# A change to a kernel

A Trainium2 kernel in Tile. Each change is traced through the code before it is run; then its result is given, and at the end why.

## The inputs

From the reference program:

~~~python
D_MODEL = 2048
BATCH = 1
SEQ = 256
DEPTH = 1
N_META = 16
D_MIX = 2 * D_MODEL
D_CONV = D_MIX // 2
CONV_GROUPS = 16
SHORT_CONV_W = 3
D_SSM = D_MIX - D_CONV
SSM_HEAD_DIM = 64
SSM_HEADS = D_SSM // SSM_HEAD_DIM
SSM_GROUPS = 8
SSM_HEADS_PER_GROUP = SSM_HEADS // SSM_GROUPS
SSM_STATE = 128
SSM_CONV_W = 4
CHUNK = 128
SSD_FRONT_PAD = CHUNK - N_META
D_XBC = D_SSM + 2 * SSM_GROUPS * SSM_STATE
D_IN_PROJ = 3 * D_CONV + D_SSM + D_XBC + SSM_HEADS
D_FF = 4 * D_MODEL
EPS = 1e-6
DT_MIN = 1e-3
DT_MAX = 1e-1
kernel_name = "hymba_shortconv_ssd_hybrid_layer"
_first_inputs = setup_inputs
_narrow_inputs = setup_inputs
~~~

The reference program's inputs, by name, type and shape:

~~~text
x: float32 [1, 256, 2048]
meta_tokens: float32 [16, 2048]
w_in: float32 [1, 2048, 12320]
short_conv_w: float32 [1, 3, 2048]
conv_norm_g: float32 [1, 2048]
ssm_conv_w: float32 [1, 4, 4096]
ssm_conv_b: float32 [1, 4096]
dt_bias: float32 [1, 32]
a_log: float32 [1, 32]
d_skip: float32 [1, 32]
ssm_norm_g: float32 [1, 2048]
w_out: float32 [1, 4096, 2048]
pre_mix_g: float32 [1, 2048]
post_mix_g: float32 [1, 2048]
pre_mlp_g: float32 [1, 2048]
post_mlp_g: float32 [1, 2048]
w_ff1: float32 [1, 2048, 8192]
w_ff2: float32 [1, 8192, 2048]
~~~

## The kernel

This version passes the check below.

~~~python
from contextlib import ExitStack
import numpy as np
import concourse.bass as bass
import concourse.tile as tile
from concourse import mybir
from concourse._compat import with_exitstack
F32 = mybir.dt.float32
F32R = mybir.dt.float32r
BF16 = mybir.dt.bfloat16
AF = mybir.ActivationFunctionType
ALU = mybir.AluOpType
AX = mybir.AxisListType
P = 128
D = 2048
SEQ = 256
META = 16
T = SEQ + META
KD = D // P
DFF = 4 * D
NFF = DFF // P
NCONV = 16
NGRP = 8
EPS = 1e-6
O_B, O_C, O_V, O_Z, O_X = 0, 2048, 4096, 6144, 8192
O_SB, O_SC, O_DT = 10240, 11264, 12288
V_G0, V_G2, V_GCN, V_GSN, V_SCW, V_CW, V_CB, V_DSK, V_DTB, V_AL = (
    0, 16, 32, 48, 64, 112, 240, 272, 288, 289)
NV = 290
C_ID, C_MASK, C_REP, C_SEL, C_M4, C_OZ, C_HOT, C_NS = (
    0, 128, 256, 384, 392, 396, 397, 403)
NCST = 787
def bc(ap, axis, shape):
    return ap.unsqueeze(axis).broadcast_to(shape)
@with_exitstack
def hymba_layer(ctx: ExitStack, tc: tile.TileContext, ht, x, meta, vec, cst, g1, g3,
                w_in, w_out, w_ff1, w_ff2, out):
    nc = tc.nc
    PSUM = bass.MemoryType.PSUM
    mm = nc.tensor.matmul
    tr = nc.tensor.transpose
    stt = nc.vector.scalar_tensor_tensor
    ts = nc.vector.tensor_scalar
    mul = nc.vector.tensor_mul
    act = nc.scalar.activation
    const = ctx.enter_context(tc.tile_pool(name="const", bufs=1))
    ring = ctx.enter_context(tc.tile_pool(name="ring", bufs=3))
    yctx = ctx.enter_context(ExitStack())
    nrm = yctx.enter_context(tc.tile_pool(name="nrm", bufs=1, side="right"))
    pm = ctx.enter_context(tc.tile_pool(name="pm", bufs=4, space=PSUM))
    pa = ctx.enter_context(tc.tile_pool(name="pa", bufs=3, space=PSUM))
    pn = ctx.enter_context(tc.tile_pool(name="pn", bufs=1, space=PSUM))
    def banks(i):
        if i % 2 == 0:
            return [pm.tile([P, 512], F32, tag="mm", name="mm") for _ in range(4)]
        return ([pa.tile([P, 512], F32, tag="aux", name="mm") for _ in range(3)]
                + [pn.tile([P, 512], F32, tag="n", name="mm")])
    def auxbank():
        return pa.tile([P, 512], F32, tag="aux", name="aux")
    def rsqrt(r, v, t):
        act(t, v, AF.Sqrt)
        nc.vector.reciprocal(r, t)
        stt(t, r, -0.5, v, op0=ALU.mult, op1=ALU.mult)
        mul(t, t, r)
        stt(r, t, 1.5, r, op0=ALU.add, op1=ALU.mult)
    aux, clock = [], [0]
    def later(delay, fn):
        aux.append((clock[0] + delay, fn))
    def chain(steps):
        if steps:
            (delay, fn), rest = steps[0], steps[1:]
            def run():
                fn()
                chain(rest)
            later(delay, run)
    def pump():
        clock[0] += 1
        due = [a for a in aux if a[0] <= clock[0]]
        if due:
            first = min(due, key=lambda a: a[0])
            aux.remove(first)
            first[1]()
    def drain():
        while aux:
            pump()
    def kp(w, k0, nk, c0, n):
        return w[k0 * P:(k0 + nk) * P, c0:c0 + n].rearrange("(k p) n -> p k n", p=P)
    groups = []
    for q in range(4):
        conv, ssm = [("c", q), ("v", q), ("b", q)], [("s", 2 * q), ("s", 2 * q + 1)]
        groups += [("z", q)] + (conv + ssm if q == 0 else ssm + conv)
    pieces = []
    for kind, i in groups:
        for j in range(4):
            if kind == "s":
                segs = [(0, O_X + 256 * i, 256), (256, O_SB + P * i, P), (384, O_SC + P * i, P)]
            else:
                base = {"z": O_Z, "c": O_C, "v": O_V, "b": O_B}[kind]
                segs = [(0, base + 512 * i, 512)]
            pieces.append((4, [(d, d + n, kp(w_in, 4 * j, 4, c, n)) for d, c, n in segs]))
    k_out = [2 * (8 * half + 2 * q + i) for q in range(4) for half in range(2) for i in range(2)]
    k_ff = list(range(0, NFF, 2))
    base_out = len(pieces)
    pieces += [(2, [(0, 1024, kp(w_out, k, 2, 1024 * h, 1024))]) for h in range(2) for k in k_out]
    base_ff1 = len(pieces)
    pieces += [(4, [(0, 512, kp(w_ff1, 4 * j, 4, 512 * n, 512))]) for n in range(16) for j in range(4)]
    base_ff2 = len(pieces)
    pieces += [(2, [(0, 1024, kp(w_ff2, k, 2, 1024 * h, 1024))]) for h in range(2) for k in k_ff]
    parts = {}
    def fetch(i):
        nk = pieces[i][0]
        got = []
        for t, d, n in (("raw", F32, 3), ("wh", F32R, 3), ("wl", F32R, 2)):
            more = t == "wl" and i >= base_out and i % 3 == 2
            tile_ = (wl3 if more else ring).tile([P, 2048], d, tag=t, name=t, bufs=1 if more else n)
            got.append(tile_.rearrange("p (k n) -> p k n", k=nk))
        return got
    def rows_in(i, raw, ks):
        for lo, hi, src in pieces[i][1]:
            nc.sync.dma_start(raw[:, ks, lo:hi], src[:, ks])
    def halve(raw, wh, wl, ks):
        nc.scalar.copy(wh[:, ks], raw[:, ks])
        nc.vector.tensor_sub(wl[:, ks], raw[:, ks], wh[:, ks])
    def load(i):
        if i >= len(pieces) or i in parts:
            return
        nk = pieces[i][0]
        raw, wh, wl = fetch(i)
        rows_in(i, raw, slice(0, nk))
        step = 1 if base_ff1 < i < base_ff1 + 3 else nk // 2
        for k in range(0, nk, step):
            halve(raw, wh, wl, slice(k, k + step))
        parts[i] = (wh, wl)
    def piece(i):
        for d in range(3):
            load(i + d)
        return parts[i]
    vec_sb = const.tile([P, NV], F32, name="vec_sb")
    cst_sb = const.tile([P, NCST], F32, name="cst_sb")
    ident = cst_sb[:, C_ID:C_ID + P]
    ones = const.tile([P, P], F32, name="ones")
    nc.vector.memset(ones, 1.0)
    nsel = nrm.tile([P, 6, 64], F32R, name="nsel")
    hot = nrm.tile([P, 6, P], F32R, name="hot")
    rhl = nrm.tile([P, SEQ], F32R, name="rhl")
    def vcol(i):
        return vec_sb[:, i:i + 1]
    ybuf = yctx.enter_context(tc.tile_pool(name="ybuf", bufs=1, side="right"))
    yt = [ybuf.tile([P, 2, SEQ], F32, tag=f"y{i}", name=f"y{i}") for i in range(16)]
    def scratch(tag, dtype=F32):
        t = nrm.tile([P, 2, SEQ], dtype, tag=tag, name=tag)
        return t.rearrange("p a b -> p (a b)")
    quarters = {}
    def sumsq(q, y2, rows):
        sq, sqh, sql = scratch("sq"), scratch("sqh", F32R), scratch("sql", F32R)
        act(sq, y2.rearrange("p a b -> p (a b)"), AF.Square)
        nc.scalar.copy(sqh, sq)
        nc.vector.tensor_sub(sql, sq, sqh)
        def products():
            if q not in quarters:
                quarters[q] = [pn.tile([P, 512], F32, tag="n", name="nps"), 0]
            ps, n = quarters[q]
            for t in range(2):
                for s_ in (sqh, sql):
                    mm(ps[:64, :SEQ], lhsT=nsel[:, rows[t]], rhs=s_[:, t * SEQ:(t + 1) * SEQ],
                       start=(n == 0), stop=(n == 15))
                    n += 1
            quarters[q][1] = n
            if n == 16:
                norm_rows(q)
                chain([(8 if i == 0 else 1, lambda i=i: norm_apply(q, i)) for i in range(4)])
        later(5, products)
    def norm_rows(q):
        ps = quarters[q][0]
        v = scratch("nv")[:64, :SEQ]
        rt = scratch("nr")[:64]
        r, t = rt[:, :SEQ], rt[:, SEQ:]
        ts(v, ps[:64, :SEQ], EPS, None, op0=ALU.add)
        rsqrt(r, v, t)
        nc.vector.tensor_copy(rhl[:64], r)
        nc.vector.tensor_sub(rhl[32:64], r[32:64], rhl[32:64])
    def norm_apply(q, i):
        rb = auxbank()
        if i < 2:
            y2, gcol, slots = yt[2 * q + i], V_GCN + 4 * q + 2 * i, (2 * i, 2 * i + 1)
        else:
            y2, gcol, slots = yt[8 + 2 * q + i - 2], V_GSN + 4 * q + 2 * (i - 2), (2 + i,)
        for n, slot in enumerate(slots):
            mm(rb[:, n * SEQ:(n + 1) * SEQ], lhsT=hot[:, slot], rhs=rhl, start=True, stop=True)
        for t in range(2):
            n = t if i < 2 else 0
            stt(y2[:, t], y2[:, t], vcol(gcol + t), rb[:, n * SEQ:(n + 1) * SEQ],
                op0=ALU.mult, op1=ALU.mult)
    with ExitStack() as p1:
        xp = p1.enter_context(tc.tile_pool(name="xp", bufs=1, side="right"))
        sp = p1.enter_context(tc.tile_pool(name="sp", bufs=1))
        XH = [xp.tile([P, T], F32R, name=f"XH{k}") for k in range(KD)]
        XL = [xp.tile([P, T], F32R, name=f"XL{k}") for k in range(KD)]
        R0 = xp.tile([P, T], F32, name="R0")
        R0sq = xp.tile([P, T], F32, name="R0sq")
        dtt = xp.tile([P, 4, 32], F32, name="dtt")
        hlx = xp.tile([P, 2, P], F32, name="hlx")
        ah = xp.tile([P, 2, 4, P], F32R, name="ah")
        idb = xp.tile([P, P], BF16, name="idb")
        mkb = xp.tile([P, 4, P], BF16, name="mkb")
        xs0 = sp.tile([P, 2, T], F32, tag="xs", name="hs0", bufs=2)
        hs = [xs0[:, 0], xs0[:, 1]] + [yt[k].rearrange("p a b -> p (a b)")[:, :T] for k in range(2, KD)]
        wdt = sp.tile([P, 2, 256], F32, tag="xd", name="wdt").rearrange("p a b -> p (a b)")
        warm = xp.tile([P, 1], F32, name="warm")
        act(warm, ones[:, 0:1], AF.Square)
        nc.sync.dma_start(vec_sb, vec)
        nc.gpsimd.dma_start(cst_sb, cst)
        nc.gpsimd.dma_start(wdt.rearrange("p (k n) -> p k n", k=KD), kp(w_in, 0, KD, O_DT, 32))
        rq = xp.tile([P, 3, 3], F32, name="rq")
        def split_input(k):
            if k % 4 == 0:
                first.append(fetch(k // 4))
                parts[k // 4] = first[-1][1:]
            one = slice(k % 4, k % 4 + 1)
            nc.sync.dma_start(hs[k], ht[k * P:(k + 1) * P, :])
            rows_in(k // 4, first[-1][0], one)
            halve(*first[-1], one)
            act(XH[k], hs[k], AF.Copy, scale=vcol(V_G0 + k))
            stt(XL[k], hs[k], vcol(V_G0 + k), XH[k].bitcast(F32), op0=ALU.mult, op1=ALU.subtract)
        first = []
        def norm_input(k):
            xg = sp.tile([P, T], F32, tag="acc", name="xg", bufs=3)
            stt(xg, hs[k], vcol(V_G0 + k), R0, op0=ALU.mult, op1=ALU.mult)
            nc.scalar.copy(XH[k], xg)
            nc.vector.tensor_sub(XL[k], xg, XH[k])
        def input_norms():
            v, r, t = rq[:, 0], rq[:, 1], rq[:, 2]
            nc.vector.memset(v, 0.0)
            for i, (src, n) in enumerate(((meta, META), (x[:P], P), (x[P:], P))):
                xn = ring.tile([P, 2048], F32, tag="raw", name="xn")[:n]
                nc.sync.dma_start(xn, src)
                act(xn, xn, AF.Square, accum_out=v[:n, i:i + 1])
            ts(v, v, 1.0 / D, EPS, op0=ALU.mult, op1=ALU.add)
            rsqrt(r, v, t)
            dg = sp.tile([P, T], F32, tag="th", name="dg", bufs=2)
            ps = auxbank()
            for i, (lo, n) in enumerate(((0, META), (META, P), (META + P, P))):
                ts(dg[:n, lo:lo + n], ident[:n, :n], r[:n, i:i + 1], None, op0=ALU.mult)
                mm(ps[:, lo:lo + n], lhsT=ones[:n], rhs=dg[:n, lo:lo + n], start=True, stop=True)
            nc.scalar.copy(R0, ps[:, :T])
            act(R0sq, R0, AF.Square)
        def small(tag, dtype=F32):
            if tag not in ("e", "d", "sts"):
                return scratch(tag, dtype)
            shape = [P, 2, 256] if tag == "sts" else [P, 4, P]
            t = sp.tile(shape, dtype, tag=tag, name="dt_" + tag, bufs=1 if tag == "sts" else 2)
            return t.rearrange("p a b -> p (a b)")
        dts = {}
        def dt_proj():
            wdh = small("sqh", F32R)
            wdl = small("sql", F32R)
            nc.scalar.copy(wdh, wdt)
            nc.vector.tensor_sub(wdl, wdt, wdh)
            dp = auxbank()
            for k in range(KD):
                ks = slice(32 * k, 32 * (k + 1))
                mm(dp[:32, :T], lhsT=wdh[:, ks], rhs=XH[k], start=(k == 0), stop=False)
                mm(dp[:32, :T], lhsT=wdh[:, ks], rhs=XL[k], start=False, stop=False)
                mm(dp[:32, :T], lhsT=wdl[:, ks], rhs=XH[k], start=False, stop=(k == KD - 1))
            dv = small("sts")[:32, :T]
            mul(dv, dp[:32, :T], R0[:32])
            ts(dv, dv, vec_sb[:32, V_DTB:V_DTB + 1], None, op0=ALU.add)
            dts["dv"] = dv
        def dt_softplus(step):
            if step == 0:
                dts.update(zip(("e", "s", "q", "p", "dt"),
                               (small(n)[:32, :T] for n in ("sq", "nv", "nr", "e", "d"))))
            v, e, s_, q_, p_, dt_ = (dts[n] for n in ("dv", "e", "s", "q", "p", "dt"))
            if step == 0:
                stt(e, v, -1.0, v, op0=ALU.mult, op1=ALU.max)
                act(e, e, AF.Exp, scale=-1.0)
                ts(q_, e, 2.0, None, op0=ALU.add)
                nc.vector.reciprocal(q_, q_)
            elif step == 1:
                mul(s_, e, q_)
                mul(q_, s_, s_)
                ts(p_, q_, 1.0 / 15.0, None, op0=ALU.mult)
            elif step < 5:
                for n in ((13, 11), (9, 7), (5, 3))[step - 2]:
                    stt(p_, p_, 1.0 / n, q_, op0=ALU.add, op1=ALU.mult)
            else:
                stt(p_, p_, 1.0, s_, op0=ALU.add, op1=ALU.mult)
                ts(v, v, 0.0, None, op0=ALU.max)
                stt(dt_, p_, 2.0, v, op0=ALU.mult, op1=ALU.add)
        def dt_decay():
            dt_ = dts["dt"]
            one1 = small("nr")
            ad, acs = small("sq")[:32, :T], small("nv")
            nc.vector.memset(one1, 1.0)
            nc.vector.memset(acs, 0.0)
            an = sp.tile([32, 1], F32, tag="an", name="an")
            act(an, vec_sb[:32, V_AL:V_AL + 1], AF.Exp)
            ts(ad, dt_, an, -1.0, op0=ALU.mult, op1=ALU.mult)
            for a, b in ((0, META), (META, META + P), (META + P, T)):
                nc.vector.tensor_tensor_scan(acs[:32, a:b], one1[:32, :b - a], ad[:, a:b], 0.0,
                                             op0=ALU.mult, op1=ALU.add)
            dd = small("sts")[:32, :META + P]
            for a, b in ((0, META), (META, META + P)):
                act(dd[:, a:b], acs[:32, a:b], AF.Exp, bias=acs[:32, b - 1:b], scale=-1.0)
            mul(dd, dd, dt_[:, :META + P])
            dts.update(acs=acs, dd=dd)
        def dt_flip():
            dt_, dd = dts["dt"], dts["dd"]
            tq = auxbank()
            tr(tq[:, 0:32], dt_[:, META:META + P], ident[:32, :32])
            tr(tq[:, 32:64], dt_[:, META + P:T], ident[:32, :32])
            tr(tq[:, 64:96], dd[:, META:META + P], ident[:32, :32])
            tr(tq[:META, 96:128], dd[:, :META], ident[:32, :32])
            nc.vector.tensor_copy(dtt[:, 0:3].rearrange("p a b -> p (a b)"), tq[:, 0:96])
            nc.vector.tensor_copy(dtt[:META, 3], tq[:META, 96:128])
        def dt_stack():
            acs = dts["acs"]
            rep = auxbank()
            mm(rep[:, :SEQ], lhsT=cst_sb[:, C_REP:C_REP + P], rhs=acs[:, META:T], start=True, stop=True)
            ahi, alo = small("sqh", F32R)[:, :SEQ], small("sq")[:, :SEQ]
            nc.vector.tensor_copy(ahi, rep[:, :SEQ])
            nc.vector.tensor_sub(alo, rep[:, :SEQ], ahi)
            ahf = ahi.bitcast(F32)
            m4 = cst_sb[:, C_M4:C_M4 + 4]
            nc.vector.memset(hlx[0:64], 1.0)
            for c in range(2):
                cs = slice(P * c, P * (c + 1))
                ts(hlx[64:96, c], ahf[64:96, cs], -1.0, None, op0=ALU.mult)
                ts(hlx[96:128, c], alo[96:128, cs], -1.0, None, op0=ALU.mult)
                for lo, hi, src in ((0, 32, ahf), (32, 64, alo)):
                    mul(ah[lo:hi, c], bc(src[lo:hi, cs], 1, [32, 4, P]),
                                         bc(m4[lo:hi], 2, [32, 4, P]))
                for lo, hi in ((64, 96), (96, 128)):
                    nc.vector.tensor_copy(ah[lo:hi, c], bc(m4[lo:hi], 2, [32, 4, P]))
        def dt_consts():
            nc.vector.tensor_copy(idb, ident)
            nc.vector.tensor_copy(mkb, bc(cst_sb[:, C_MASK:C_MASK + P], 1, [P, 4, P]))
            ts(vec_sb[:, V_CW:V_DSK], vec_sb[:, V_CW:V_DSK], 0.5, None, op0=ALU.mult)
            nc.vector.tensor_copy(nsel.rearrange("p i m -> p (i m)"), cst_sb[:, C_NS:C_NS + 384])
            for i in range(6):
                nc.vector.tensor_copy(hot[:, i], cst_sb[:, C_HOT + i:C_HOT + i + 1].broadcast_to([P, P]))
            nc.vector.memset(rhl.bitcast(F32), 0.0)
        pers = p1.enter_context(tc.tile_pool(name="pers", bufs=1))
        xem, bmt = [], []
        for i in range(2):
            a = pers.tile([P, 256], F32, name=f"xem{i}")
            b = pers.tile([P, P], F32, name=f"bmt{i}")
            nc.gpsimd.memset(a, 0.0)
            nc.gpsimd.memset(b, 0.0)
            xem.append(a)
            bmt.append(b)
        def conv4(ps, ft, width, off, dst):
            n = off + width
            raw = sp.tile([P, T], F32, tag="ev", name="ev", bufs=2)
            nc.scalar.copy(raw[:, :n], ps)
            acc = sp.tile([P, T], F32, tag="acc", name="acc", bufs=3)[:, :width]
            th = sp.tile([P, T], F32, tag="th", name="th", bufs=2)[:, :width]
            act(acc, raw[:, off:n], AF.Identity, scale=vcol(V_CW + 96 + ft), bias=vcol(V_CB + ft))
            for k in (2, 1, 0):
                s = 3 - k
                a0 = max(0, s - off)
                stt(acc[:, a0:], raw[:, off - s + a0:n - s], vcol(V_CW + 32 * k + ft), acc[:, a0:],
                    op0=ALU.mult, op1=ALU.add)
            act(th, acc, AF.Tanh)
            stt(dst, th, 1.0, acc, op0=ALU.add, op1=ALU.mult)
        sz = {}
        def silu2(dst, z):
            th = sp.tile([P, T], F32, tag="th", name="th", bufs=2)
            act(th[:, :SEQ], z, AF.Tanh, scale=0.5)
            stt(dst, th[:, :SEQ], 1.0, z, op0=ALU.add, op1=ALU.mult)
        def first_gate(g, t):
            mul(sz[g][:, t], sz[g][:, t], R0[:, META:])
            silu2(sz[g][:, t], sz[g][:, t])
        def heads(ap):
            return ap.rearrange("p (h d) -> p h d", h=4)
        def ssd(g, xs, bf, cf):
            xe, bm = xem[g % 2], bmt[g % 2]
            sel = cst_sb[:, C_SEL + g:C_SEL + g + 1]
            xd = sp.tile([P, 2, 256], F32, tag="xd", name="xd")
            xe1 = sp.tile([P, 256], F32, tag="xe1", name="xe1")
            b1 = sp.tile([P, P], F32, tag="b1", name="b1")
            cb = sp.tile([P, 2, P], F32, tag="cb", name="cb")
            sts = sp.tile([P, 2, 256], F32, tag="sts", name="sts")
            es, ds = [], []
            got = {}
            def dts_of(i, n):
                return bc(dtt[:n, i, 4 * g:4 * g + 4], 2, [n, 4, 64])
            def flip_x():
                t1 = auxbank()
                for c in range(2):
                    for t in range(2):
                        tr(t1[:, (2 * c + t) * P:(2 * c + t + 1) * P],
                           xs[:, t, META + P * c:META + P * (c + 1)], ident)
                for c in range(2):
                    mul(heads(xd[:, c]), heads(t1[:, c * 256:(c + 1) * 256]), dts_of(c, P))
                mul(heads(xe1), heads(t1[:, 0:256]), dts_of(2, P))
            def flip_b():
                t2 = auxbank()
                for t in range(2):
                    tr(t2[:META, t * P:(t + 1) * P], xs[:, t, :META], ident)
                tr(t2[:META, 256:384], bf[:, :META], ident)
                tr(t2[:, 384:512], bf[:, META:META + P], ident)
                mul(heads(xe[:META]), heads(t2[:META, 0:256]), dts_of(3, META))
                nc.scalar.copy(bm[:META], t2[:META, 256:384])
                nc.scalar.copy(b1, t2[:, 384:512])
            def c_times_b():
                cbp = auxbank()
                for c in range(2):
                    mm(cbp[:, c * P:(c + 1) * P], lhsT=bf[:, META + P * c:META + P * (c + 1)],
                       rhs=cf[:, P * c:P * (c + 1)], start=True, stop=True)
                nc.scalar.copy(cb.rearrange("p a b -> p (a b)"), cbp[:, :256])
                lz = sp.tile([P, P], F32R, tag="lz", name="lz")
                ts(lz, cst_sb[:, C_OZ:C_OZ + 1].broadcast_to([P, P]), sel, None, op0=ALU.mult)
                got["lz"] = lz
            def states():
                s_ = auxbank()
                mm(s_[:, 0:256], lhsT=bm, rhs=xe, start=True, stop=True)
                mm(s_[:, 256:512], lhsT=b1, rhs=xe1, start=True, stop=True)
                nc.scalar.copy(sts[:, 0], s_[:, 0:256])
                mul(heads(sts[:, 1]), heads(sts[:, 0]), got["last"].unsqueeze(2).broadcast_to([P, 4, 64]))
                nc.vector.tensor_add(sts[:, 1], sts[:, 1], s_[:, 256:512])
            def from_start(c):
                def run():
                    pe = auxbank()
                    mm(pe, lhsT=got["lz"], rhs=ah[:, c].rearrange("p r l -> p (r l)"), start=True, stop=True)
                    e = sp.tile([P, 4, P], F32, tag="e", name="e", bufs=2)
                    act(e.rearrange("p r l -> p (r l)"), pe, AF.Exp)
                    es.append(e)
                    lg = sp.tile([P, P], F32R, tag="lg", name="lg", bufs=2)
                    ts(lg, hlx[:, c], sel, None, op0=ALU.mult)
                    got["lg"] = lg
                    if c == 0:
                        got["last"] = sp.tile([P, 4], F32, tag="last", name="last")
                        nc.scalar.copy(got["last"], e[:, :, P - 1])
                    mul(e, e, bc(cf[:, P * c:P * (c + 1)], 1, [P, 4, P]))
                return run
            def within(c):
                def run():
                    pd = auxbank()
                    mm(pd, lhsT=idb, rhs=mkb.rearrange("p r l -> p (r l)"), start=True, stop=False)
                    mm(pd, lhsT=got["lg"], rhs=ah[:, c].rearrange("p r l -> p (r l)"), start=False, stop=True)
                    d_ = sp.tile([P, 4, P], F32, tag="d", name="d_", bufs=2)
                    act(d_.rearrange("p r l -> p (r l)"), pd, AF.Exp)
                    ds.append(d_)
                    mul(d_, d_, bc(cb[:, c], 1, [P, 4, P]))
                return run
            def outputs(c):
                def run():
                    if c == 0:
                        got["y"] = auxbank()
                    yp = got["y"]
                    for t in range(2):
                        cols = slice(t * 256 + c * P, t * 256 + (c + 1) * P)
                        for first in (True, False):
                            for j in range(2):
                                r = 2 * t + j
                                hsl = slice(r * 64, (r + 1) * 64)
                                mm(yp[64 * j:64 * (j + 1), cols],
                                   lhsT=xd[:, c, hsl] if first else sts[:, c, hsl],
                                   rhs=ds[c][:, r] if first else es[c][:, r],
                                   start=first, stop=not first)
                return run
            def gate():
                y2 = yt[8 + g]
                for t in range(2):
                    stt(y2[:, t], xs[:, t, META:], vcol(V_DSK + 2 * g + t),
                        got["y"][:, t * SEQ:(t + 1) * SEQ], op0=ALU.mult, op1=ALU.add)
                stt(y2, sz.pop(g), 0.5, y2, op0=ALU.mult, op1=ALU.mult)
            def norm():
                sumsq(g // 2, yt[8 + g], (4 + g % 2, 4 + g % 2))
            chain([(5, flip_x), (1, flip_b), (1, c_times_b), (1, from_start(0)), (1, within(0)),
                   (1, states), (1, from_start(1)), (1, within(1)), (2, outputs(0)), (1, outputs(1)),
                   (1, gate), (1, norm)])
        def product(o, wh, wl, k, f, kk, lo):
            fs = slice(f * P, (f + 1) * P)
            mm(o, lhsT=wh[:, k, fs], rhs=XH[kk][:, lo:], start=(kk == 0), stop=False)
            mm(o, lhsT=wh[:, k, fs], rhs=XL[kk][:, lo:], start=False, stop=False)
            mm(o, lhsT=wl[:, k, fs], rhs=XH[kk][:, lo:], start=False, stop=(kk == KD - 1))
        t_lo = {"z": META, "b": META, "c": META - 2, "v": META - 2}
        for gi, (kind, idx) in enumerate(groups):
            raw_x = gi < 4
            ps = banks(0)
            if kind == "s":
                xs = sp.tile([P, 2, T], F32, tag="xs", name="xs", bufs=2)
                bf = sp.tile([P, T], F32, tag="bf", name="bf", bufs=2)
                cf = sp.tile([P, SEQ], F32, tag="cf", name="cf", bufs=2)
            elif kind == "z":
                for g in (2 * idx, 2 * idx + 1):
                    sz[g] = sp.tile([P, 2, SEQ], F32, tag="sz", name="sz", bufs=2)
            elif kind == "c":
                cs_t = sp.tile([P, 4, SEQ + 2], F32, tag="cs", name="cs_t")
            for j in range(4):
                if gi == 0:
                    for k in range(4 * (j + (j > 0)), min(4 * j + 8, KD)):
                        split_input(k)
                if gi > 0 or j == 3:
                    for d in range(3):
                        load(4 * gi + j + d)
                if gi == 1 and j == 1:
                    input_norms()
                wh, wl = parts[4 * gi + j]
                if gi == 4:
                    for k in range(4 * j, 4 * j + 4):
                        norm_input(k)
                if gi == 0:
                    for k in range(4):
                        for f in range(4):
                            product(ps[f][:, :SEQ], wh, wl, k, f, 4 * j + k, META)
                for f in range(4):
                    if kind == "s":
                        lo = 0 if f < 3 else META - 4
                    else:
                        lo = t_lo[kind]
                    o = ps[f][:, :T - lo]
                    for k in range(4 if gi else 0):
                        product(o, wh, wl, k, f, 4 * j + k, lo)
                    if j < 3:
                        pump()
                        continue
                    if kind == "s":
                        if f < 2:
                            conv4(o, 2 * idx + f, T, 0, xs[:, f])
                        elif f == 2:
                            conv4(o, 16 + idx, T, 0, bf)
                        else:
                            conv4(o, 24 + idx, SEQ, 4, cf)
                    elif kind == "z":
                        z = sz[2 * idx + f // 2][:, f % 2]
                        if raw_x:
                            nc.scalar.copy(z, o)
                        else:
                            silu2(z, o)
                    elif kind == "c":
                        nc.scalar.copy(cs_t[:, f], o)
                        if raw_x:
                            mul(cs_t[:, f], cs_t[:, f], R0sq[:, META - 2:])
                    elif kind == "v":
                        ft = 4 * idx + f
                        q = sp.tile([P, T], F32, tag="ev", name="q", bufs=2)[:, :SEQ + 2]
                        mul(q, cs_t[:, f], o)
                        yy = yt[2 * idx + f // 2][:, f % 2]
                        act(yy, q[:, 2:], AF.Copy, scale=vcol(V_SCW + 32 + ft))
                        stt(yy, q[:, 1:SEQ + 1], vcol(V_SCW + 16 + ft), yy, op0=ALU.mult, op1=ALU.add)
                        stt(yy, q[:, 0:SEQ], vcol(V_SCW + ft), yy, op0=ALU.mult, op1=ALU.add)
                    else:
                        yy = yt[2 * idx + f // 2][:, f % 2]
                        mul(yy, yy, o)
                        if raw_x:
                            mul(yy, yy, R0[:, META:])
                        if f % 2:
                            later(1, lambda q=idx, i=f // 2: sumsq(q, yt[2 * q + i], (2 * i, 2 * i + 1)))
                    pump()
            if gi == 1:
                steps = [(1, lambda g=g, t=t: first_gate(g, t)) for g in range(2) for t in range(2)]
                steps += [(1, dt_proj)] + [(2 if i < 2 else 1, lambda i=i: dt_softplus(i)) for i in range(6)]
                chain(steps + [(1, dt_decay), (6, dt_stack), (1, dt_flip), (1, dt_consts)])
            if kind == "s":
                ssd(idx, xs, bf, cf)
    jit = ctx.enter_context(tc.tile_pool(name="jit", bufs=3))
    wl3 = ctx.enter_context(tc.tile_pool(name="wl3", bufs=1))
    left = ctx.enter_context(tc.tile_pool(name="left", bufs=1))
    def tok_stationary(base, korder, src, parity, dst, gain, ssq, done):
        npc = len(korder)
        split = {}
        def prep(i):
            if i <= 2 * npc:
                load(base + i)
            if i >= 2 * npc or i in split:
                return
            yh = jit.tile([P, 2, SEQ], F32R, tag="jh", name="jh")
            yl = jit.tile([P, 2, SEQ], F32R, tag="jl", name="jl")
            s = src[korder[i % npc] // 2]
            nc.scalar.copy(yh, s)
            nc.vector.tensor_sub(yl, s, yh)
            split[i] = (yh, yl)
        for h in range(2):
            four = banks(parity + h)
            ps = [four[:2], four[2:]]
            for step in [[i] for i in range(npc - 2)] + [[npc - 2, npc - 1]]:
                for i in step:
                    for d in range(3):
                        prep(npc * h + i + d)
                for blk in range(2):
                    bs = slice(blk * P, (blk + 1) * P)
                    for nb in range(2):
                        ns = slice(512 * nb, 512 * (nb + 1))
                        o = ps[blk][nb]
                        for i in step:
                            wh, wl = parts[base + npc * h + i]
                            yh, yl = split[npc * h + i]
                            for k in range(2):
                                first = i == 0 and k == 0
                                last = i == npc - 1 and k == 1
                                mm(o, lhsT=yh[:, k, bs], rhs=wh[:, k, ns], start=first, stop=False)
                                mm(o, lhsT=yh[:, k, bs], rhs=wl[:, k, ns], start=False, stop=False)
                                mm(o, lhsT=yl[:, k, bs], rhs=wh[:, k, ns], start=False, stop=last)
                        pump()
                        if step[-1] == npc - 1:
                            ns = slice(1024 * h + 512 * nb, 1024 * h + 512 * (nb + 1))
                            square_sum(o, ssq[:, blk, 2 * h + nb:2 * h + nb + 1])
                            if h == 1 and nb == 1:
                                mean_square(ssq[:, blk])
                            mul(dst[:, blk, ns], o, gain[:, ns])
                    if h == 1 and step[-1] == npc - 1:
                        done(blk)
    def square_sum(ap, total):
        junk = left.tile([P, 512], F32, tag="junk", name="junk")
        act(junk, ap, AF.Square, accum_out=total)
    def mean_square(sums):
        nc.vector.reduce_sum(rv[:, 0:1], sums, axis=AX.X)
        ts(rv[:, 0:1], rv[:, 0:1], 1.0 / D, EPS, op0=ALU.mult, op1=ALU.add)
    def rstd(dst):
        rsqrt(dst, rv[:, 0:1], rv[:, 1:2])
    hres = left.tile([P, 2, D], F32, name="hres")
    ssq = left.tile([P, 3, 2, 4], F32, name="ssq")
    rr = left.tile([P, 3, 2], F32, name="rr")
    rv = left.tile([P, 2], F32, name="rv")
    R2 = left.tile([P, SEQ], F32, name="R2")
    dg2 = left.tile([P, 2, P], F32, name="dg2")
    xpool = ExitStack()
    xr = xpool.enter_context(tc.tile_pool(name="xr", bufs=1))
    xt = [xr.tile([P, D], F32, name="xt0")]
    gt = xr.tile([P, D], F32, name="g1t")
    xt.append(xr.tile([P, D], F32, name="xt1"))
    nc.scalar.dma_start(gt, g1.partition_broadcast(P).rearrange("p a b -> p (a b)"))
    for blk in range(2):
        nc.scalar.dma_start(xt[blk], x[blk * P:(blk + 1) * P, :])
    def residual(blk):
        r = rr[:, 0, blk:blk + 1]
        rstd(r)
        for nb in range(4):
            ns = slice(512 * nb, 512 * (nb + 1))
            stt(hres[:, blk, ns], hres[:, blk, ns], r, xt[blk][:, ns], op0=ALU.mult, op1=ALU.add)
    tok_stationary(base_out, k_out, yt, 0, hres, gt, ssq[:, 0], residual)
    drain()
    xpool.close()
    yctx.close()
    h2pool = ExitStack()
    h2p = h2pool.enter_context(tc.tile_pool(name="h2p", bufs=1, reuse_waits="tile"))
    hbp = ctx.enter_context(tc.tile_pool(name="hbp", bufs=1, side="right"))
    hb = [hbp.tile([P, 2, SEQ], F32, tag=f"h{i}", name=f"h{i}") for i in range(NFF // 2)]
    H2 = {k: [h2p.tile([P, SEQ], F32R, tag=f"h2{a}{k}", name=f"h2{a}{k}") for a in "hl"]
          for k in list(range(4, KD)) + list(range(4))}
    for blk in range(2):
        bs = slice(blk * P, (blk + 1) * P)
        for k4 in range(4):
            tp = pm.tile([P, 512], F32, tag="mm", name="tp")
            for k in range(4):
                tr(tp[:, k * P:(k + 1) * P], hres[:, blk, (4 * k4 + k) * P:(4 * k4 + k + 1) * P], ident)
            flat = jit.tile([P, 4, P], F32, tag="jh", name="flat")
            nc.scalar.copy(flat.rearrange("p k t -> p (k t)"), tp)
            for k in range(4):
                hi, lo = H2[4 * k4 + k]
                g = vcol(V_G2 + 4 * k4 + k)
                end_act = act(hi[:, bs], flat[:, k], AF.Copy, scale=g)
                end_dve = stt(lo[:, bs], flat[:, k], g, hi[:, bs].bitcast(F32), op0=ALU.mult, op1=ALU.subtract)
            if k4 == 0:
                first_dve, first_act = end_dve, end_act
    def second_norm():
        for blk in range(2):
            for nb in range(4):
                square_sum(hres[:, blk, 512 * nb:512 * (nb + 1)], ssq[:, 1, blk, nb:nb + 1])
            mean_square(ssq[:, 1, blk])
            rstd(rr[:, 1, blk:blk + 1])
            ts(dg2[:, blk], ident, rr[:, 1, blk:blk + 1], None, op0=ALU.mult)
        def spread():
            r2p = pm.tile([P, 512], F32, tag="mm", name="r2p")
            for blk in range(2):
                mm(r2p[:, blk * P:(blk + 1) * P], lhsT=ones, rhs=dg2[:, blk], start=True, stop=True)
            nc.scalar.copy(R2, r2p[:, :SEQ])
        later(3, spread)
    tpool = h2pool.enter_context(tc.tile_pool(name="tpool", bufs=2))
    for n in range(16):
        ps = banks(n + 1)
        for j in range(4):
            if n == 0 and j == 0:
                with tc.issue_after(first_dve.ins), tc.issue_after(first_act.ins):
                    piece(base_ff1)
            wh, wl = piece(base_ff1 + 4 * n + j)
            for f in range(4):
                fs = slice(f * P, (f + 1) * P)
                o = ps[f][:, :SEQ]
                for k in range(4):
                    kk = 4 * j + k
                    hh, hl = H2[kk]
                    mm(o, lhsT=wh[:, k, fs], rhs=hh, start=(kk == 0), stop=False)
                    mm(o, lhsT=wh[:, k, fs], rhs=hl, start=False, stop=False)
                    mm(o, lhsT=wl[:, k, fs], rhs=hh, start=False, stop=(kk == KD - 1))
                pump()
                if j == 3:
                    ft = 4 * n + f
                    t_ = tpool.tile([P, SEQ], F32, tag="t", name="t_")
                    stt(t_, o, 0.0, R2, op0=ALU.max, op1=ALU.mult)
                    act(hb[ft // 2][:, ft % 2], t_, AF.Square)
            if n == 0 and j == 1:
                with tc.issue_after(end_act.ins):
                    second_norm()
    h2pool.close()
    fr = ctx.enter_context(tc.tile_pool(name="fr", bufs=1))
    fg = fr.tile([P, 2, D], F32, name="fg")
    g3t = fr.tile([P, D], F32, name="g3t")
    nc.scalar.dma_start(g3t, g3.partition_broadcast(P).rearrange("p a b -> p (a b)"))
    def result(blk):
        r = rr[:, 2, blk:blk + 1]
        rstd(r)
        for nb in range(4):
            ns = slice(512 * nb, 512 * (nb + 1))
            stt(fg[:, blk, ns], fg[:, blk, ns], r, hres[:, blk, ns], op0=ALU.mult, op1=ALU.add)
            nc.sync.dma_start(out[blk * P:(blk + 1) * P, ns], fg[:, blk, ns])
    tok_stationary(base_ff2, k_ff, hb, 1, fg, g3t, ssq[:, 2], result)
def _constants():
    c = np.zeros((P, NCST), np.float32)
    p = np.arange(P)
    c[p, C_ID + p] = 1.0
    c[:, C_MASK:C_MASK + P] = np.where(p[None, :] >= p[:, None], 0.0, -1e30)
    c[p % 32, C_REP + p] = 1.0
    for g in range(NGRP):
        c[:, C_SEL + g] = (p % 32) // 4 == g
    for r in range(4):
        c[:, C_M4 + r] = (p % 32) % 4 == r
    c[:, C_OZ] = p < 64
    for i in range(6):
        c[:, C_HOT + i] = (p % 32 == i) & (p < 64)
        for m in (i, 32 + i):
            c[:, C_NS + 64 * i + m] = 1.0 / 128 if i < 4 else 1.0 / 256
    return c
def kernel(**inputs):
    import concourse.bacc as bacc
    from concourse.bass_utils import run_bass_kernel_spmd
    a = {k: np.asarray(v) for k, v in inputs.items()}
    def cols(v):
        return np.asarray(v).reshape(-1, P).T
    vec = np.concatenate([
        cols(a["pre_mix_g"][0]), cols(a["pre_mlp_g"][0]), cols(a["conv_norm_g"][0]),
        cols(a["ssm_norm_g"][0]),
        *[cols(a["short_conv_w"][0, k]) for k in range(3)],
        *[cols(a["ssm_conv_w"][0, k]) for k in range(4)],
        cols(a["ssm_conv_b"][0]),
        cols(np.repeat(a["d_skip"][0], 64)),
        np.tile(a["dt_bias"][0], 4)[:, None], np.tile(a["a_log"][0], 4)[:, None],
    ], axis=1)
    arrays = {
        "ht": np.ascontiguousarray(np.concatenate([a["meta_tokens"], a["x"][0]], axis=0).T),
        "x": np.ascontiguousarray(a["x"][0]),
        "meta": np.ascontiguousarray(a["meta_tokens"]),
        "vec": np.ascontiguousarray(vec),
        "cst": _constants(),
        "g1": np.ascontiguousarray(a["post_mix_g"]),
        "g3": np.ascontiguousarray(a["post_mlp_g"]),
        "w_in": np.ascontiguousarray(a["w_in"][0]),
        "w_out": np.ascontiguousarray(a["w_out"][0]),
        "w_ff1": np.ascontiguousarray(a["w_ff1"][0]),
        "w_ff2": np.ascontiguousarray(a["w_ff2"][0]),
    }
    nc = bacc.Bacc("TRN2", target_bir_lowering=False, num_devices=1)
    args = [nc.dram_tensor(n, v.shape, F32, kind="ExternalInput").ap() for n, v in arrays.items()]
    args.append(nc.dram_tensor("out", (SEQ, D), F32, kind="ExternalOutput").ap())
    with tile.TileContext(nc) as tc:
        hymba_layer(tc, *args)
    r = run_bass_kernel_spmd(nc, [arrays], core_ids=[0])
    return r.results[0]["out"].reshape(1, SEQ, D)
~~~

## The check

Each version is built for the chip and then run in the instruction-level simulator with its race detector on. The run must end, and the outputs must be finite and agree with the reference within bounds. A version can fail by a data race, a semaphore race, a deadlock, NaN or inf, wrong values, a read of memory that it has not written, or a refusal by the build. The simulator fills memory that was never written with NaN and refuses most reads of bytes that still belong to an earlier tile. Tile gives a tile its slot at its first write; tiles of one tag take their slots in the order in which the code first writes them, while other ready work may be reordered; a deadlock over slots is found when the kernel is built. The race detector takes semaphore waits and drains, with what follows from them, as order. Queue order serves between TensorE's matmuls and transposes, except in the row-tile case below; on another engine it does not order a compute instruction's write after an earlier compute instruction's read, whatever the distance. It also counts as data races, when nothing orders them, two engines on one PSUM bank and 32-partition quadrant, reads included; two matmuls from different row tiles of one tiling mode into one bank and quadrant; and two Pool instructions in which different Q7 cores both read or both write the same 16 partitions, the cores being counted from each operand's start partition. A wait on an engine's compute instruction covers its earlier compute instructions. Most reads of SBUF or PSUM bytes last written under another tensor's name are refused, padding included.

## Change 1, to the kernel above

~~~diff
--- before.py
+++ after.py
@@ -23,16 +23,16 @@
 EPS = 1e-6
 O_B, O_C, O_V, O_Z, O_X = 0, 2048, 4096, 6144, 8192
 O_SB, O_SC, O_DT = 10240, 11264, 12288
-V_G0, V_G2, V_GCN, V_GSN, V_SCW, V_CW, V_CB, V_DSK, V_DTB, V_AL = (
-    0, 16, 32, 48, 64, 112, 240, 272, 288, 289)
-NV = 290
+V_G0, V_GCN, V_GSN, V_SCW, V_CW, V_CB, V_DSK, V_DTB, V_AL = (
+    0, 16, 32, 48, 96, 224, 256, 272, 273)
+NV = 274
 C_ID, C_MASK, C_REP, C_SEL, C_M4, C_OZ, C_HOT, C_NS = (
     0, 128, 256, 384, 392, 396, 397, 403)
 NCST = 787
 def bc(ap, axis, shape):
     return ap.unsqueeze(axis).broadcast_to(shape)
 @with_exitstack
-def hymba_layer(ctx: ExitStack, tc: tile.TileContext, ht, x, meta, vec, cst, g1, g3,
+def hymba_layer(ctx: ExitStack, tc: tile.TileContext, ht, x, meta, vec, cst, g1, g2, g3,
                 w_in, w_out, w_ff1, w_ff2, out):
     nc = tc.nc
     PSUM = bass.MemoryType.PSUM
@@ -110,8 +110,13 @@
         nk = pieces[i][0]
         got = []
         for t, d, n in (("raw", F32, 3), ("wh", F32R, 3), ("wl", F32R, 2)):
-            more = t == "wl" and i >= base_out and i % 3 == 2
-            tile_ = (wl3 if more else ring).tile([P, 2048], d, tag=t, name=t, bufs=1 if more else n)
+            if i == base_ff1 - 1 and t != "raw":
+                pool, n = last, 1
+            elif t == "wl" and i >= base_out and i % 3 == 2:
+                pool, n = wl3, 1
+            else:
+                pool = ring
+            tile_ = pool.tile([P, 2048], d, tag=t, name=t, bufs=n)
             got.append(tile_.rearrange("p (k n) -> p k n", k=nk))
         return got
     def rows_in(i, raw, ks):
@@ -558,7 +563,7 @@
     jit = ctx.enter_context(tc.tile_pool(name="jit", bufs=3))
     wl3 = ctx.enter_context(tc.tile_pool(name="wl3", bufs=1))
     left = ctx.enter_context(tc.tile_pool(name="left", bufs=1))
-    def tok_stationary(base, korder, src, parity, dst, gain, ssq, done):
+    def tok_stationary(base, korder, src, parity, dst, gain, ssq, tail, done, between):
         npc = len(korder)
         split = {}
         def prep(i):
@@ -572,36 +577,45 @@
             nc.scalar.copy(yh, s)
             nc.vector.tensor_sub(yl, s, yh)
             split[i] = (yh, yl)
+        def products(o, h, i, blk, nb):
+            ns, bs = slice(512 * nb, 512 * (nb + 1)), slice(blk * P, (blk + 1) * P)
+            wh, wl = parts[base + npc * h + i]
+            yh, yl = split[npc * h + i]
+            for k in range(2):
+                first, last = i == 0 and k == 0, i == npc - 1 and k == 1
+                mm(o, lhsT=yh[:, k, bs], rhs=wh[:, k, ns], start=first, stop=False)
+                mm(o, lhsT=yh[:, k, bs], rhs=wl[:, k, ns], start=False, stop=False)
+                mm(o, lhsT=yl[:, k, bs], rhs=wh[:, k, ns], start=False, stop=last)
+        def leave(o, h, blk, nb):
+            ns = slice(1024 * h + 512 * nb, 1024 * h + 512 * (nb + 1))
+            square_sum(o, ssq[:, blk, 2 * h + nb:2 * h + nb + 1])
+            if h == 1 and nb == 1:
+                mean_square(ssq[:, blk])
+            mul(dst[:, blk, ns], o, gain[:, ns])
         for h in range(2):
             four = banks(parity + h)
             ps = [four[:2], four[2:]]
-            for step in [[i] for i in range(npc - 2)] + [[npc - 2, npc - 1]]:
-                for i in step:
-                    for d in range(3):
-                        prep(npc * h + i + d)
+            n = npc - tail if h == 1 else npc - 1
+            for i in range(n):
+                for d in range(3):
+                    prep(npc * h + i + d)
                 for blk in range(2):
-                    bs = slice(blk * P, (blk + 1) * P)
                     for nb in range(2):
-                        ns = slice(512 * nb, 512 * (nb + 1))
-                        o = ps[blk][nb]
-                        for i in step:
-                            wh, wl = parts[base + npc * h + i]
-                            yh, yl = split[npc * h + i]
-                            for k in range(2):
-                                first = i == 0 and k == 0
-                                last = i == npc - 1 and k == 1
-                                mm(o, lhsT=yh[:, k, bs], rhs=wh[:, k, ns], start=first, stop=False)
-                                mm(o, lhsT=yh[:, k, bs], rhs=wl[:, k, ns], start=False, stop=False)
-                                mm(o, lhsT=yl[:, k, bs], rhs=wh[:, k, ns], start=False, stop=last)
+                        products(ps[blk][nb], h, i, blk, nb)
                         pump()
-                        if step[-1] == npc - 1:
-                            ns = slice(1024 * h + 512 * nb, 1024 * h + 512 * (nb + 1))
-                            square_sum(o, ssq[:, blk, 2 * h + nb:2 * h + nb + 1])
-                            if h == 1 and nb == 1:
-                                mean_square(ssq[:, blk])
-                            mul(dst[:, blk, ns], o, gain[:, ns])
-                    if h == 1 and step[-1] == npc - 1:
-                        done(blk)
+            for i in range(n, npc + (h == 0)):
+                prep(npc * h + i)
+            prep(npc * (h + 1))
+            for blk in range(2):
+                for nb in range(2):
+                    for i in range(n, npc):
+                        products(ps[blk][nb], h, i, blk, nb)
+                        pump()
+                        if h == 1:
+                            between(blk, nb, i - n)
+                    leave(ps[blk][nb], h, blk, nb)
+                if h == 1:
+                    done(blk)
     def square_sum(ap, total):
         junk = left.tile([P, 512], F32, tag="junk", name="junk")
         act(junk, ap, AF.Square, accum_out=total)
@@ -618,42 +632,55 @@
     dg2 = left.tile([P, 2, P], F32, name="dg2")
     xpool = ExitStack()
     xr = xpool.enter_context(tc.tile_pool(name="xr", bufs=1))
-    xt = [xr.tile([P, D], F32, name="xt0")]
-    gt = xr.tile([P, D], F32, name="g1t")
-    xt.append(xr.tile([P, D], F32, name="xt1"))
-    nc.scalar.dma_start(gt, g1.partition_broadcast(P).rearrange("p a b -> p (a b)"))
+    xt = [xr.tile([P, D], F32, name=f"xt{blk}") for blk in range(2)]
+    last = xpool.enter_context(tc.tile_pool(name="last", bufs=1))
+    gains = xpool.enter_context(tc.tile_pool(name="gains", bufs=1))
+    g1t = gains.tile([P, D], F32, name="g1t")
+    g2t = gains.tile([P, D], F32, name="g2t")
+    for t, src in ((g1t, g1), (g2t, g2)):
+        nc.scalar.dma_start(t, src.partition_broadcast(P).rearrange("p a b -> p (a b)"))
     for blk in range(2):
         nc.scalar.dma_start(xt[blk], x[blk * P:(blk + 1) * P, :])
+    flips = {}
     def residual(blk):
         r = rr[:, 0, blk:blk + 1]
         rstd(r)
-        for nb in range(4):
-            ns = slice(512 * nb, 512 * (nb + 1))
+        for c in range(4):
+            ns = slice(512 * c, 512 * (c + 1))
             stt(hres[:, blk, ns], hres[:, blk, ns], r, xt[blk][:, ns], op0=ALU.mult, op1=ALU.add)
-    tok_stationary(base_out, k_out, yt, 0, hres, gt, ssq[:, 0], residual)
+            mul(xt[blk][:, ns], hres[:, blk, ns], g2t[:, ns])
+    def flip(blk, c):
+        tp = flips[blk][c]
+        for k in range(4):
+            tr(tp[:, k * P:(k + 1) * P], xt[blk][:, (4 * c + k) * P:(4 * c + k + 1) * P], ident)
+    def between(blk, nb, i):
+        if blk == 1 and nb == 1 and i < 2:
+            if not flips:
+                flips[0] = banks(0)
+            flip(0, i)
+    tok_stationary(base_out, k_out, yt, 0, hres, g1t, ssq[:, 0], 3, residual, between)
     drain()
+    flip(0, 2)
+    flip(0, 3)
+    flips[1] = banks(1)
     xpool.close()
     yctx.close()
     h2pool = ExitStack()
     h2p = h2pool.enter_context(tc.tile_pool(name="h2p", bufs=1, reuse_waits="tile"))
     hbp = ctx.enter_context(tc.tile_pool(name="hbp", bufs=1, side="right"))
     hb = [hbp.tile([P, 2, SEQ], F32, tag=f"h{i}", name=f"h{i}") for i in range(NFF // 2)]
-    H2 = {k: [h2p.tile([P, SEQ], F32R, tag=f"h2{a}{k}", name=f"h2{a}{k}") for a in "hl"]
-          for k in list(range(4, KD)) + list(range(4))}
+    H2 = {c: [h2p.tile([P, 4, SEQ], F32R, tag=f"h2{a}{c}", name=f"h2{a}{c}") for a in "hl"]
+          for c in (2, 3, 0, 1)}
     for blk in range(2):
         bs = slice(blk * P, (blk + 1) * P)
-        for k4 in range(4):
-            tp = pm.tile([P, 512], F32, tag="mm", name="tp")
-            for k in range(4):
-                tr(tp[:, k * P:(k + 1) * P], hres[:, blk, (4 * k4 + k) * P:(4 * k4 + k + 1) * P], ident)
-            flat = jit.tile([P, 4, P], F32, tag="jh", name="flat")
-            nc.scalar.copy(flat.rearrange("p k t -> p (k t)"), tp)
-            for k in range(4):
-                hi, lo = H2[4 * k4 + k]
-                g = vcol(V_G2 + 4 * k4 + k)
-                end_act = act(hi[:, bs], flat[:, k], AF.Copy, scale=g)
-                end_dve = stt(lo[:, bs], flat[:, k], g, hi[:, bs].bitcast(F32), op0=ALU.mult, op1=ALU.subtract)
-            if k4 == 0:
+        for c in range(4):
+            if blk == 1:
+                flip(1, c)
+            tp = flips[blk][c].rearrange("p (k t) -> p k t", k=4)
+            hi, lo = H2[c]
+            end_act = nc.scalar.copy(hi[:, :, bs], tp)
+            end_dve = nc.vector.tensor_sub(lo[:, :, bs], tp, hi[:, :, bs])
+            if c == 0:
                 first_dve, first_act = end_dve, end_act
     def second_norm():
         for blk in range(2):
@@ -670,7 +697,7 @@
         later(3, spread)
     tpool = h2pool.enter_context(tc.tile_pool(name="tpool", bufs=2))
     for n in range(16):
-        ps = banks(n + 1)
+        ps = banks(n)
         for j in range(4):
             if n == 0 and j == 0:
                 with tc.issue_after(first_dve.ins), tc.issue_after(first_act.ins):
@@ -681,7 +708,7 @@
                 o = ps[f][:, :SEQ]
                 for k in range(4):
                     kk = 4 * j + k
-                    hh, hl = H2[kk]
+                    hh, hl = (t[:, k] for t in H2[j])
                     mm(o, lhsT=wh[:, k, fs], rhs=hh, start=(kk == 0), stop=False)
                     mm(o, lhsT=wh[:, k, fs], rhs=hl, start=False, stop=False)
                     mm(o, lhsT=wl[:, k, fs], rhs=hh, start=False, stop=(kk == KD - 1))
@@ -706,7 +733,7 @@
             ns = slice(512 * nb, 512 * (nb + 1))
             stt(fg[:, blk, ns], fg[:, blk, ns], r, hres[:, blk, ns], op0=ALU.mult, op1=ALU.add)
             nc.sync.dma_start(out[blk * P:(blk + 1) * P, ns], fg[:, blk, ns])
-    tok_stationary(base_ff2, k_ff, hb, 1, fg, g3t, ssq[:, 2], result)
+    tok_stationary(base_ff2, k_ff, hb, 0, fg, g3t, ssq[:, 2], 2, result, lambda *a: None)
 def _constants():
     c = np.zeros((P, NCST), np.float32)
     p = np.arange(P)
@@ -730,7 +757,7 @@
     def cols(v):
         return np.asarray(v).reshape(-1, P).T
     vec = np.concatenate([
-        cols(a["pre_mix_g"][0]), cols(a["pre_mlp_g"][0]), cols(a["conv_norm_g"][0]),
+        cols(a["pre_mix_g"][0]), cols(a["conv_norm_g"][0]),
         cols(a["ssm_norm_g"][0]),
         *[cols(a["short_conv_w"][0, k]) for k in range(3)],
         *[cols(a["ssm_conv_w"][0, k]) for k in range(4)],
@@ -745,6 +772,7 @@
         "vec": np.ascontiguousarray(vec),
         "cst": _constants(),
         "g1": np.ascontiguousarray(a["post_mix_g"]),
+        "g2": np.ascontiguousarray(a["pre_mlp_g"]),
         "g3": np.ascontiguousarray(a["post_mlp_g"]),
         "w_in": np.ascontiguousarray(a["w_in"][0]),
         "w_out": np.ascontiguousarray(a["w_out"][0]),
~~~

### Trace

**Step 1. The diff in order.**
- Constants: `V_G2` goes, later columns shift by 16, `NV` = 274; `g2` becomes an argument.
- `fetch`: for piece `base_ff1 - 1`, `wh` and `wl` come from pool `last`.
- `tok_stationary`: helpers `products` and `leave`; `tail` pieces run bank by bank, with a `between` callback.
- Pools: `xr` holds `xt0`, `xt1`; new `last` (16 KiB) and `gains` (16 KiB).
- `residual` also writes `hres * g2` into `xt[blk]`; `flip` transposes it into `flips[blk]`, which are `banks(0)` (tag `mm`) and `banks(1)` (tags `aux`, `n`).
- After `xpool.close()`: H2 is grouped as 8 tiles of 4 KiB; `flip(1, c)` runs inside the loop; the copies read PSUM directly.
- FF1: `banks(n + 1)` becomes `banks(n)`, and the H2 indexing follows the grouping.
- FF2: parity 0, tail 2.
- Host: the `vec` columns lose `pre_mlp_g`; array `g2` is added between `g1` and `g3`.

**Step 2. Columns and arguments.** Widths are 16 (g0), 16 (gcn), 16 (gsn), 48 (scw), 128 (cw), 32 (cb), 16 (dsk), 1, 1. Starts are 0, 16, 32, 48, 96, 224, 256, 272, 273, total 274. All match. `arrays` order g1, g2, g3 matches the signature.

**Step 3. `last` in `fetch`.** There are 24 groups, so `base_out` = 96, and `k_out` has 16 entries, so `base_ff1` = 128 and the special piece is 127. Phase 1 loads at most 4·23+3+2 = 97, before `last` is bound but away from 127. `products` binds its own local `last`, so the pool name is not overwritten.

**Step 4. SBUF bytes during the out projection.** Left side: const 1120+3168+512 = 4800; ring 65536; jit 12288; wl3 8192; left 2048+16384+96+32+32+1024+1024 = 20640. The sum is 111456. With xr, last and gains at 49152 it is 160608. Right side: nrm 1536+3072+1024+10240 = 15872, ybuf 32768. The total is 209248 against about 208 KiB. In FF1: 111456 + 32768 + 2048 + 65536 = 211808. Both fit by this count.

**Step 5. Slots in the tail.** In half 1 of the out projection n = 13. Pieces 125, 126, 127 are held together with 128. `wh`: 125, 126 and 128 in the three ring slots, 127 in `last`. `wl`: 125 in `wl3` (125 % 3 = 2), 126 in ring, 127 in `last`, 128 in `wl3`. Piece 128's `wl` waits for 125's last product, at blk 1, nb 1, i 0. Do those products need anything behind 128? They need only halves already written and banks already held, so there is no cycle. `jh` and `jl` hold 13, 14, 15 in three slots.

**Step 6. Accumulation groups.** Per bank, `start` is set at i = 0, k = 0 and `stop` at i = npc−1, k = 1. Each output has a whole bank, and every i from 0 to npc−1 is multiplied once. `leave` reads after the last product. Values hold.

**Step 7. `flip` operands.** `tr` takes a fp32 [128,128] block and writes 512 bytes in each quarter of a bank. `tensor_sub(lo, tp, hi)` has one PSUM input, within the limit of one PSUM tensor input that the Trainium skill's PSUM page gives for VectorE. ScalarE copies `tp` and VectorE then reads it together with `hi`, so the read-after-write on `hi` orders the two engines on that bank. The gain is applied to `xt` per column, which is the model dimension before the flip. Correct.

**Step 8. `xt[1]` after `xpool.close()`.** H2 tiles are laid in order 2, 3, 0, 1; by sizes, H2[3] lies over `xt1`. The blk 0 write of H2[3] is coded before `flip(1, c)` reads `xt[1]`. Does the release of `xt1` count those late reads? If a release depends on all accessors, H2[3] waits for the flips, and these need only `xt1` and the `aux`/`n` banks, with no cycle. If it does not, stale or foreign bytes would be read. How a closed pool treats later accesses is not in the printed lines; this stays open as a risk.

**Step 9. PSUM tenants of tag `mm` in FF1.** Pool `pm` has 4 slots. Before the change, n = 0 took `banks(1)` (`aux` ×3, `n`), leaving `mm` free. Now n = 0 takes `banks(0)`: four `mm` tiles. Their predecessors are `flips[0]`, released after the blk 0 copies. At j = 0 each f writes `ps[f]`, so all four slots are occupied.

Who else asks for `mm`? `second_norm` is called after j = 1 and ends with `later(3, spread)`. `aux` was emptied by `drain()`, so the pumps at j = 2, f = 0, 1, 2 bring the clock to the due value, and `spread` runs at f = 2. It executes `r2p = pm.tile([P, 512], F32, tag="mm", name="r2p")` and writes it with `mm`. The diff does not touch those lines. `r2p` is the fifth `mm` tile after `flips[0]`, with all four slots held by n = 0.

**Step 10. Can a slot come free?** A bank `ps[f]` ends with its last reader, at j = 3: `stt(t_, o, 0.0, R2, op0=ALU.max, op1=ALU.mult)`. That reads `R2`. `R2` is written only by `nc.scalar.copy(R2, r2p[:, :SEQ])`, coded earlier at j = 2, so every one of these four `stt` depends on that copy. The copy depends on the matmuls into `r2p`, which need a slot of `mm`.

The loop is: `r2p` first write → release of `ps[0]` → `stt` on `ps[0]` → `R2` → `r2p`. For f = 1, 2, 3 it is identical. Could reordering help by writing `r2p` before one of `ps`? First writes of one tag follow code order, and the four `ps` tiles are written at j = 0, ahead of `spread`. No schedule escapes.

**Step 11. Other places.** FF1 n = 15 now ends on `banks(15)`, and FF2 starts with `banks(0)`, so the alternation holds. H2 indexing `t[:, k] for t in H2[j]` gives block 4j+k, as needed. In the second call the `between` lambda does nothing.

**Step 12. Weighing.** The slot cycle of steps 9 and 10 is certain on every schedule and would be found when the kernel is built. The late reads of `xt[1]` are uncertain and rest on unseen behaviour. The forecast is a deadlock over the `mm` slots, with `r2p` waiting for a bank whose reader waits for `R2`.

Verdict before the run: it deadlocks (chance of passing: 3 in 100).

### Result

The version deadlocked.

~~~text
DeadlockException: Deadlock detected!
Tile r2p_9025 (needed by I-9026, InstMatmult from kernel.py::695) is waiting for a slot of tag 'mm' of pool 'pm' (bufs=4); all of that tag's slots are held by mm_8817, mm_8818, mm_8819, mm_8820.
Tile wh_9410 (needed by I-9413, InstTensorCopy from kernel.py::126) is waiting for a slot of tag 'wh' (without tag= or offset=, a tile's tag is its name) of pool 'ring' (bufs=3); all of that tag's slots are held by wh_9226, wh_9282, wh_9354.
Tile raw_9593 (needed by I-9596, InstDMACopy from kernel.py::124) is waiting for a slot of tag 'raw' (without tag= or offset=, a tile's tag is its name) of pool 'ring' (bufs=3); all of that tag's slots are held by raw_9409, raw_9465, raw_9521.
If the tiles on a line above must be live at the same time, raise bufs= for their tag or give some of them another tag.
  line 785, in kernel: with tile.TileContext(nc) as tc:
~~~

## Trying a fix

Steps 9 and 10 found this fault: r2p_9025, needed by I-9026, is the fifth bank of tag 'mm' (bufs=4). The holders mm_8817 to mm_8820 are FF1's n = 0 banks, whose readers need R2. The 'wh' and 'raw' lines are later weight loads queued behind it.

~~~diff
--- before.py
+++ after.py
@@ -691,5 +691,5 @@
             ts(dg2[:, blk], ident, rr[:, 1, blk:blk + 1], None, op0=ALU.mult)
         def spread():
-            r2p = pm.tile([P, 512], F32, tag="mm", name="r2p")
+            r2p = pa.tile([P, 512], F32, tag="aux", name="r2p")
             for blk in range(2):
                 mm(r2p[:, blk * P:(blk + 1) * P], lhsT=ones, rhs=dg2[:, blk], start=True, stop=True)
~~~

At n = 0 the aux banks last belonged to flips[1], whose copies do not need R2, so r2p gets a slot. It is first written before the three aux banks of n = 1 and ends with the copy into R2, so no new cycle forms. The message lists no H2 tile as waiting, which eases step 8, but the late reads of xt[1] remain the main risk, with the SBUF total and any hidden fault in FF2 behind them. Chance of passing: 88 in 100.

The patched version passed the check.

The pass confirms that moving `r2p` to tag `aux` breaks the cycle through `R2`; the patched version was not run on a chip. It cures the fault for the check. The whole change stays. One `aux` bank of n = 1 now waits for the copy into `R2`, as one `mm` bank of n = 1 did before the change. The code shows no other place to mend. The pass shows that the pools fit, not the byte sums themselves.

## Why change 1 failed

The rule comes from the check: a tag whose slots are all held gives none until one is released, and tiles of one tag are first written in code order. A tile whose result the last readers of all the holders need therefore cannot be a later tenant of the holders' own tag.

The `r2p` line is the same in the passing kernel. There `banks(n + 1)` put group 0 on tags `aux` and `n`, so the `mm` slots, last used by the transposes `tp`, came free without `R2`.

On a chip. The build stops while the instructions are being ordered, so no program exists and nothing reaches a chip.

The trace in hindsight. The forecast of a deadlock was right. Step 9 decided it by counting `r2p` as the fifth `mm` tile, and step 10 by closing the cycle through `R2`. Step 2's 274 columns and step 3's piece 127 hold on a recount.

Step 8 left the late `xt[1]` reads open: "this stays open as a risk". The failing build does not settle it. The patched version keeps those reads after `xpool.close()` and passed, so for this check they are sound. It also shows that the pools fit, as step 4 expected, though not each byte count.

To carry over. When a change alters which PSUM tag a group's accumulators take, list every other tile of that tag first written while the group is open, and check whether the group's own evacuation needs its result.
